# A change to a kernel

A Trainium2 kernel in raw Bass. Each change is traced through the code before it is run; then its result is given, and at the end why.

## The inputs

From the reference program:

~~~python
D_MODEL = 1024
BATCH = 1
SEQ = 256
DEPTH = 1
D_MIX = D_MODEL
ATTN_HEADS = 8
HEAD_DIM = 64
D_ATTN = ATTN_HEADS * HEAD_DIM
CONV_GROUPS = 8
D_CONV = D_MIX - D_ATTN
CONV_WIDTH = 3
IDX_HEADS = 8
IDX_DIM = 64
MAX_TOPK = 256
Q_BLOCK = 128
PEER_HEADS = 8
PEER_KEYS = 128
PEER_EXPERTS = PEER_KEYS * PEER_KEYS
PEER_HALF = 128
PEER_QDIM = 2 * PEER_HALF
PEER_TOPK = 16
EPS = 1e-6
SPLITS = [D_ATTN, D_ATTN, D_ATTN, D_CONV, D_CONV, D_CONV, IDX_HEADS * IDX_DIM, IDX_DIM, IDX_HEADS]
D_IN = sum(SPLITS)
DEPTH_2 = 2
N_Q_HEADS = 8
N_KV_HEADS = 2
ATTN_WIDTH = N_Q_HEADS * HEAD_DIM
KV_WIDTH = N_KV_HEADS * HEAD_DIM
WINDOW = 128
ATTN_BLOCK = 128
GMLP_GROUPS = 4
GMLP_GROUP_DIM = 128
GMLP_WIDTH = GMLP_GROUPS * GMLP_GROUP_DIM
CHUNK = 128
SPLITS_2 = (ATTN_WIDTH, KV_WIDTH, KV_WIDTH, ATTN_WIDTH,
          GMLP_WIDTH, GMLP_WIDTH, GMLP_WIDTH, D_MODEL, D_MODEL)
IN_WIDTH = sum(SPLITS_2)
ALPHA = (2 * DEPTH_2) ** 0.25
BETA = (8 * DEPTH_2) ** -0.25
LN_EPS = 1e-5
def setup_inputs(seed=0):
    out = dict(first_inputs(seed))
    for name, value in second_inputs(seed + 1).items():
        if name != "x":
            out[name + "_2"] = value
    return out
def setup_inputs(seed=0):
    import zlib
    import numpy as np
    out = dict(_drawn_inputs(seed))
    spreads = {}
    factors = {'norm2_w': 3.552,
     'q_norm_w': 8.0,
     'k_norm_w': 8.0,
     'conv_b': 8.0,
     'attn_out_norm_w': 4.049,
     'conv_out_norm_w': 4.512,
     'b_in_2': 8.0,
     'attn_sinks_2': 58.396,
     'gmlp_ln_g_2': 64.0,
     'gmlp_ln_b_2': 64.0,
     'b_spatial_2': 29.177,
     'b_out_2': 3.041}
    for name, (base, spread) in spreads.items():
        noise = np.random.default_rng([zlib.crc32(name.encode()), seed]).standard_normal(out[name].shape)
        drawn = base * np.exp(spread * noise) if base else spread * noise
        out[name] = __import__('jax').numpy.asarray(drawn.astype(out[name].dtype))
    for name, factor in factors.items():
        out[name] = (out[name] * factor).astype(out[name].dtype)
    return out
~~~

## The kernel

This version passes the check below. Parts that the changes do not touch are left out, as marked.

~~~python
from collections import namedtuple
from contextlib import ExitStack
import concourse.bass as bass
from concourse import mybir
ALU = mybir.AluOpType
ACT = mybir.ActivationFunctionType
AX = mybir.AxisListType.X
F32 = mybir.dt.float32
F32R = mybir.dt.float32r
I32 = mybir.dt.int32
U32 = mybir.dt.uint32
P = 128
T = 256
NT = T // P
D = 1024
KC = D // P
# ... lines 17 to 33 left out
ADA_TILES = 6 * D // P
SLOTS, LOW_SLOTS = 14, 6
PAIRS = SLOTS - LOW_SLOTS
AHEAD = 2
EXPERTS = 4
N1W, N2W, B_ADA, CONV_W, CONV_B, ATT_W, CNV_W, Q_W, K_W, COLS = 0, 8, 16, 64, 76, 80, 84, 88, 89, 90
BQ, BK, BUG, BZG, BZA, BGA, BGG, BOUT, LNG, LNB, LCOLS = 0, 4, 5, 9, 13, 17, 25, 33, 41, 49, 57
RV, RVG, RSP, LROWS = 0, 128, 640, 1152
def halves(name, n=512, chunks=KC, width=256):
    return [(name, at, min(width, n - at), chunks) for at in range(0, n, width)]
UNITS_1 = halves("iq") + [("idx", 0, 136, KC)]
for name in ("q", "k", "v", "cc", "cx", "cb"):
    UNITS_1 += halves(name)
UNITS_1 += halves("out", D)
MIX_UNITS = len(UNITS_1)
def queries_of(h):
    return ("wq", h * 2 * KEYS, 2 * KEYS, KC)
def keys_of(h):
    return ("sub", h * 2 * KEYS, 4 * KEYS, 1)
for h in range(0, EXPERT_HEADS, 2):
    UNITS_1 += [queries_of(h)] + ([queries_of(1)] if h == 0 else []) + [keys_of(h)] + ([queries_of(h + 1)] if h else [])
UNITS_2 = halves("q") + [("k", 0, P, KC), ("v", 0, P, KC)] + halves("vg") + halves("ug") + halves("zg") + halves("za") + \
    halves("ga", D) + halves("gg", D) + halves("ba", D, HC) + halves("bg", D, HC) + halves("out", D)
N1, N2 = len(UNITS_1), len(UNITS_2)
Piece = namedtuple("Piece", "unit column chunks place")
def pieces(units):
    out, place = [], 0
    for n, (name, at, width, chunks) in enumerate(units):
        for j in range(width // P):
            out.append(Piece(n, j * P, chunks, place))
# ... lines 64 to 70 stand in the diff
HI_2 = "paap" + "a" * 10 + "pa" * 4 + "a" * 40
LO_2 = "p" + "d" * 37 + "p" * 20 + "d" * 4
assert len(LO_1) == len(PIECES_1) and len(LO_2) == len(PIECES_2)
def ada_column(n):
    return n if n >= 2 * KC else n // 2 + (KC if n % 2 == 0 else 0)
def starts(units):
    at = [0]
    for _, _, width, chunks in units:
        at.append(at[-1] + width * chunks)
    return at
AT_1, AT_2 = starts(UNITS_1), starts(UNITS_2)
GROUP = 4
LAYER_STEPS = 32
assert N2 % RING == 0
def groups_of(g):
    sizes = [GROUP] * (PICKS // GROUP)
    if g == NT * EXPERT_HEADS - 1:
        sizes[-1:] = [2, 1, 1]
    at, out = 0, []
    for size in sizes:
        out.append((at, size))
        at += size
    return out
LAST_PICK = NT * EXPERT_HEADS * PICKS - 1
LOW_PICKS = LAST_PICK // SLOTS * SLOTS
assert LAST_PICK % SLOTS < PAIRS
# ... lines 97 to 101 left out
class Chain:
    def __init__(self, eng, sem, spare=None):
        self.eng, self.sem, self.base, self.n, self.spare = eng, sem, 0, 0, spare
# ... lines 105 to 111 left out
    def link(self, ins):
        self.mark(ins)
        self.wait()
# ... lines 115 to 120 left out
def build(nc, a, out):
    ctx = ExitStack()
    with ctx:
        def sb(name, shape, dt=F32):
            return ctx.enter_context(nc.sbuf_tensor(name, shape, dt))
        def sem(name):
            return ctx.enter_context(nc.semaphore(name))
# ... lines 128 to 131 left out
        low_pairs = sb("low_pairs", [P, LOW_SLOTS, 2 * D])
        rows = sb("rows", [P, PAIRS, 2 * D])
# ... lines 134 to 139 left out
        cols = sb("cols", [P, COLS])
        lcol = sb("lcol", [P, LAYERS, LCOLS])
        mod = sb("mod", [P, 48])
        gain = sb("gain", [P, KC])
        eps = sb("eps", [P, 2])
        ident = sb("ident", [P, P])
        ones = sb("ones", [P, P])
        mean = sb("mean", [P, P])
        blk = sb("blk", [P, P])
        rstd = sb("rstd", [P, T])
        smax = sb("smax", [P, NT, HEADS])
        ssum = sb("ssum", [P, NT, HEADS])
        ssink = sb("ssink", [P, NT, HEADS])
        warm = sb("warm", [P, 1])
        ystat = sb("ystat", [P, NT, 2])
        top8 = sb("top8", [P, NT, 8])
        bn = sb("bn", [P, NT, 6])
        mv = sb("mv", [P, NT, 2])
        flat = rows[:, :, :].rearrange("p r d -> p (r d)")
        class Area:
            def __init__(self, ap, at=0):
                self.ap, self.at = ap, at
            def take(self, n):
                self.at += n
                assert self.at <= self.ap.shape[1]
                return self.ap[:, self.at - n:self.at]
        r1 = Area(flat)
        ada = r1.take(ADA_RING * D).rearrange("p (s d) -> p s d", s=ADA_RING)
        cbc = r1.take(D)
        sq = r1.take(KC * T).rearrange("p (c t) -> p c t", t=T)
        p_buf = [r1.take(HEADS * P), r1.take(HEADS * T)]
        pt_buf = [r1.take(HEADS * P), r1.take(HEADS * T)]
        cc = r1.take(HC * T).rearrange("p (c t) -> p c t", t=T)
        ytok = r1.take(NT * 512).rearrange("p (n f) -> p n f", n=NT)
        w1 = Area(work[:, :])
        iqT = w1.take(HC * T).rearrange("p (c t) -> p c t", t=T)
        ikT = w1.take(T)
        iw = w1.take(NT * HEADS).rearrange("p (n h) -> p n h", n=NT)
        qn = w1.take(HC * T).rearrange("p (c t) -> p c t", t=T)
        kn = w1.take(HC * T).rearrange("p (c t) -> p c t", t=T)
        v1 = w1.take(NT * 512).rearrange("p (n f) -> p n f", n=NT)
        score = [w1.take(P), w1.take(T)]
        left = [w1.take(P), w1.take(T)]
        keep = [w1.take(P), w1.take(T)]
        u = w1.take(HC * (T + 2)).rearrange("p (c t) -> p c t", t=T + 2)
        cb = w1.take(HC * T).rearrange("p (c t) -> p c t", t=T)
        yaT = iqT
        relu = p_buf
        w2 = Area(work[:, :])
        w2.take(4096)
        s_all = w2.take(NT * EXPERT_HEADS * 2 * KEYS).rearrange("p (g k) -> p g k", k=2 * KEYS)
        w3 = Area(work[:, :])
        diag = w3.take(PICKS * P).rearrange("p (j q) -> p j q", q=P)
        s_left = w3.take(2 * KEYS).rearrange("p (s k) -> p s k", s=2)
        half_top = w3.take(2 * PICKS).rearrange("p (s k) -> p s k", s=2)
        half_idx = w3.take(2 * PICKS).bitcast(U32).rearrange("p (s k) -> p s k", s=2)
        combo = w3.take(PICKS * PICKS)
        combo_left = w3.take(PICKS * PICKS)
        top = w3.take(PICKS)
        pos = w3.take(PICKS).bitcast(U32)
        place = w3.take(2 * PICKS).bitcast(U32).rearrange("p (s k) -> p s k", s=2)
        hit = w3.take(2 * PICKS * PICKS).rearrange("p (s k n) -> p s k n", s=2, n=PICKS)
        picked = w3.take(2 * PICKS).rearrange("p (s k) -> p s k", s=2)
        expert = [w3.take(PICKS).bitcast(I32) for _ in range(EXPERTS)]
        negtop = w3.take(1)
        gate = [w3.take(PICKS) for _ in range(EXPERTS)]
        gate_sum = [w3.take(1) for _ in range(EXPERTS)]
        gate_inv = [w3.take(1) for _ in range(EXPERTS)]
        dots = [w3.take(PICKS) for _ in range(2)]
        act_dots = [w3.take(PICKS) for _ in range(2)]
# ... lines 210 to 215 stand in the diff
        r4 = Area(flat)
        qT = r4.take(HC * T).rearrange("p (c t) -> p c t", t=T)
        kT = r4.take(T)
        v2 = r4.take(NT * P).rearrange("p (n f) -> p n f", n=NT)
        vg = r4.take(NT * 512).rearrange("p (n f) -> p n f", n=NT)
        p2 = r4.take(HEADS * (P + T))
        p2_buf = [p2[:, 0:HEADS * P], p2[:, HEADS * P:]]
        pt2 = r4.take(HEADS * (P + T))
        pt2_buf = [pt2[:, 0:HEADS * P], pt2[:, HEADS * P:]]
        za = r4.take(HC * T).rearrange("p (c t) -> p c t", t=T)
        ug = r4.take(HC * T).rearrange("p (c t) -> p c t", t=T)
        zg = r4.take(HC * T).rearrange("p (c t) -> p c t", t=T)
        ytok2 = r4.take(NT * 512).rearrange("p (n f) -> p n f", n=NT)
        sgg = p2[:, 0:KC * T].rearrange("p (c t) -> p c t", t=T)
        brow = r4.take(LAYERS * LROWS)[0:1].rearrange("o (l n) -> o l n", l=LAYERS)
        ya2T = qT
        sga = hT
        w4 = Area(work[:, :])
        xb = w4.take(KC * T).rearrange("p (c t) -> p c t", t=T)
        res = w4.take(KC * T).rearrange("p (c t) -> p c t", t=T)
        bias8 = w4.take(HEADS * T).rearrange("p (h k) -> p h k", k=T)
        sq2 = pt2[:, 0:KC * T].rearrange("p (c t) -> p c t", t=T)
        lnv = w4.take(LAYERS * 2 * 512).rearrange("p (l k f) -> p l k f", l=LAYERS, k=2)
        distance = rstd[:, :].bitcast(I32)
        def full(ap):
            return ap.bitcast(F32)
        pj = ctx.enter_context(nc.psum_tensor("pj", [P, 2, 512], F32))
        aux = ctx.enter_context(nc.psum_tensor("aux", [P, 6, 512], F32))
        peer_sum = [aux[:, 2 + 2 * t:4 + 2 * t, :].rearrange("p b n -> p (b n)") for t in range(NT)]
        h2_tok = [pj[:, :, :].rearrange("p b n -> p (b n)"), aux[:, 0:2, :].rearrange("p b n -> p (b n)")]
        x_loaded, c_loaded, cols_loaded, par_loaded = sem("x_loaded"), sem("c_loaded"), sem("cols_loaded"), sem("par_loaded")
# ... lines 247 to 252 stand in the diff
        c_silu = sem("c_silu")
        squares = sem("squares")
        sums = sem("sums")
        h_weighted, rstd_ready, mod_ready = sem("h_weighted"), sem("rstd_ready"), sem("mod_ready")
        std_ready = sem("std_ready")
        h_ready = sem("h_ready")
        h_scaled = sem("h_scaled")
        proj = sem("proj")
        w_hi = {"a": sem("w_hi_act"), "p": sem("w_hi_pool")}
        w_lo = {"d": sem("w_lo_dve"), "p": sem("w_lo_pool")}
        h_split, mix_hi, mix_split = sem("h_split"), sem("mix_hi"), sem("mix_split")
        xh_ready, x_split = sem("xh_ready"), sem("x_split")
        y_hi, y_split, merged_hi, merged_split = sem("y_hi"), sem("y_split"), sem("merged_hi"), sem("merged_split")
        taken_act, taken_dve = sem("taken_act"), sem("taken_dve")
        idx_raw, idx_relu, idx_score, idx_causal, keep_ready = (
            sem("idx_raw"), sem("idx_relu"), sem("idx_score"), sem("idx_causal"), sem("keep_ready"))
        qk_sq, qk_sum, qk_std, qk_ready = sem("qk_sq"), sem("qk_sum"), sem("qk_std"), sem("qk_ready")
        u_ready, conv_y, conv_sq, conv_sum, conv_std, conv_done = (
            sem("u_ready"), sem("conv_y"), sem("conv_sq"), sem("conv_sum"), sem("conv_std"), sem("conv_done"))
        def at(l, per, k):
            return k if l is None else l * per + k
        names = ("logits", "negmax", "probs", "p_turned", "p_out", "summed", "y_ready",
                 "y_sq", "y_std", "y_turned", "y_done", "sink_in", "sink_exp")
# ... lines 276 to 299 left out
        M1, M2 = len(OWN_1), len(OWN_2)
# ... lines 301 to 308 left out
        assert len(SEATS_1) == M1 and len(SEATS_2) == M2
# ... lines 310 to 312 left out
        def chunk_wait(eng, m, l=None):
            if l is None:
                eng.wait_ge(proj, SEATS_1[m][3])
            else:
                eng.wait_ge(proj, l * M2 + (M1 + SEATS_2[m][3]))
# ... lines 318 to 329 left out
        DONE_1 = done(UNITS_1[:MIX_UNITS], ("v",))
        DONE_2 = done(UNITS_2, ("vg",))
        assert DONE_1[-1] == M1 and DONE_2[-1] == M2
# ... lines 333 to 366 left out
        def split_hi(eng, n, l=None):
# ... lines 368 to 371 left out
            if before:
                if l is None:
                    eng.wait_ge(proj, DONE_1[before[-1]])
                else:
                    eng.wait_ge(proj, l * M2 + (M1 + DONE_2[before[-1]]))
            elif l is not None:
                last = [k for k, z in enumerate(plan) if z.place <= plan[n].place - PRING + span][-1]
                eng.wait_ge(proj, l * M2 + (M1 + DONE_2[last] - M2))
# ... lines 380 to 419 left out
        def _(sp):
            sp.dma_start(xT[:, :, :], a["xT"].rearrange("c p t -> p c t")).then_inc(x_loaded, 16)
            def load_ada(n):
                if n >= ADA_RING:
                    sp.wait_ge(ada_used, n - ADA_RING + 1)
                sp.dma_start(ada[:, n % ADA_RING, :], a["w_ada"][ada_column(n)]).then_inc(ada_loaded[n % ADA_RING], 16)
            def load_unit(n):
                sp.dma_start(wring[:, n % RING, 0:AT_1[n + 1] - AT_1[n]], a["w1"][:, AT_1[n]:AT_1[n + 1]]).then_inc(w_loaded[n % RING], 16)
            for n in range(2 * KC):
                load_ada(n)
                if n == UNIT_0_AFTER - 1:
                    load_unit(0)
            for n, (name, at, width, chunks) in enumerate(UNITS_1):
                if n >= RING:
                    was = n - RING
                    if was < MIX_UNITS:
                        split_wait(sp, last_piece(was, PIECES_1))
                        if UNITS_1[was][0] == "idx":
                            sp.wait_ge(proj, DONE_1[last_piece(was, PIECES_1)] + 1)
                    elif UNITS_1[was][0] == "wq":
                        sp.wait_ge(queries, UNITS_1[was][1] // P + 2)
                    else:
                        sp.wait_ge(expert_scores, UNITS_1[was][1] // (2 * KEYS) + 2)
                if n:
# ... lines 444 to 449 stand in the diff
                for n, (name, at, width, chunks) in enumerate(UNITS_2):
                    slot = (N1 + n) % RING
                    if n == 1:
                        sp.wait_ge(pair_loaded[LAST_PICK % SLOTS], 16 * (LAST_PICK // SLOTS + 1))
                        sp.sem_inc(sp_spare)
                    if n >= RING:
                        last = last_piece(n - RING, PIECES_2)
                        if last and PIECES_2[last - 1].unit == n - RING and LO_2[last - 1] != LO_2[last]:
                            split_wait(sp, last - 1, l)
                            sp.sem_inc(sp_spare)
                        split_wait(sp, last, l)
                    else:
                        k = last_piece(n - RING + N2, PIECES_2)
                        who = LO_2[k]
                        sp.wait_ge(w_lo[who], l * LO_2.count(who) + (LO_1.count(who) - LO_2[k + 1:].count(who)))
                    sp.dma_start(wring[:, slot, 0:width * chunks],
                                 a["w2"][bass.ds(l, 1), :, AT_2[n]:AT_2[n + 1]].rearrange("o p n -> (o p) n")).then_inc(w_loaded[slot], 16)
            sp.wait_ge(x_ready, KC * (1 + LAYERS))
            sp.dma_start(out.rearrange("c p t -> p c t"), xT[:, :, :]).then_inc(stored, 16)
            sp.wait_ge(stored, 16)
        @block.gpsimd
        def _(pool):
            chain = Chain(pool, pool_chain)
# ... lines 473 to 476 left out
            pool.memset(mean[:, :], 1.0 / D).then_inc(const_ready, 1)
            chain.link(pool.memset(ident[:, :], 0.0))
            pool.affine_select(out=ident[:, :], in_=ident[:, :], compare_op=ALU.not_equal, fill=1.0, base=0,
                               pattern=[[-1, P]], channel_multiplier=1).then_inc(const_ready, 1)
            chain.link(pool.memset(blk[:, :], 1.0))
# ... lines 482 to 485 left out
            pool.iota(count16[:, :], pattern=[[1, PICKS]], base=0, channel_multiplier=0).then_inc(const_ready, 1)
            pool.memset(u[:, :, 0:2], 0.0).then_inc(const_ready, 1)
            pool.wait_ge(rstd_ready, 1)
            for c in range(KC):
                pool.wait_ge(h_weighted, c + 1)
                pool.tensor_tensor(hT[:, c, :], hT[:, c, :], rstd[:, :], ALU.mult).then_inc(h_scaled, 1)
            for n in range(4, 12):
                split_lo(pool, "p", n)
            for t in range(NT):
                pool.wait_ge(idx_score, t + 1)
                pool.affine_select(out=score[t], in_=score[t], compare_op=ALU.is_ge, fill=LOW, base=t * P,
                                   pattern=[[-1, (t + 1) * P]], channel_multiplier=1).then_inc(idx_causal, 1)
                split_lo(pool, "p", 12 + t)
            for n in range(14, LO_1.rindex("p") + 1):
                split_lo(pool, "p", n)
            pool.wait_ge(par_loaded, 48)
            pool.affine_select(out=wsT[:, :, :], in_=wsT[:, :, :], compare_op=ALU.is_ge, fill=0.0, base=0,
                               pattern=[[0, LAYERS * 4], [1, P]], channel_multiplier=-1).then_inc(const_ready, 1)
            base = 4 + 2 + 4 + 4 + NT
            for c in range(HC):
                pool.wait_ge(taken_act, base + 4 + c + 1)
                pool.tensor_tensor(u[:, c, 2:], u[:, c, 2:], cc[:, c, :], ALU.mult).then_inc(u_ready, 1)
            for g in range(NT * EXPERT_HEADS):
# ... lines 509 to 514 stand in the diff
                        out=pair(n), out_offset=None, in_=a["peer_uv"],
                        in_offset=bass.IndirectOffsetOnAxis(ap=expert[g % EXPERTS][:, j:j + 1], axis=0)) \
                        .then_inc(pair_loaded[n % SLOTS], 16)
            pool.iota(distance, pattern=[[-1, T]], base=P, channel_multiplier=1).then_inc(bias_iota, 1)
            pool.wait_ge(bias_lin, HEADS)
            chain.link(pool.affine_select(out=bias8[:, :, :], in_=bias8[:, :, :], compare_op=ALU.is_ge, fill=MASKED,
                                          base=P, pattern=[[0, HEADS], [-1, T]], channel_multiplier=1))
            pool.affine_select(out=bias8[:, :, :], in_=bias8[:, :, :], compare_op=ALU.is_ge, fill=MASKED,
                               base=-1, pattern=[[0, HEADS], [1, T]], channel_multiplier=-1).then_inc(bias_ready, 1)
            pool.wait_ge(pair_used, LOW_PICKS)
            with pool.Fori(0, LAYERS) as l:
                split_hi(pool, 0, l)
                split_lo(pool, "p", 0, l)
                split_hi(pool, 3, l)
                pool.wait_ge(x_ready, l * KC + KC)
                pool.wait_ge(taken_dve, l * D2 + D1)
                pool.sem_inc(spare)
                for c in range(KC):
                    ins = pool.tensor_scalar(xb[:, c, :], xT[:, c, :], ALPHA, None, ALU.mult)
                    ins.then_inc(xb_ready, 1)
                for n in range(14, 22, 2):
                    split_hi(pool, n, l)
                for n in range(38, 58):
                    split_lo(pool, "p", n, l)
        @block.scalar
        def _(act):
            chain = Chain(act, act_chain)
            act.dma_start(cbc, a["c"].partition_broadcast(P).rearrange("p o d -> p (o d)")).then_inc(c_loaded, 16)
            act.dma_start(cols[:, :], a["cols"]).then_inc(cols_loaded, 16)
            act.wait_ge(c_loaded, 16)
            nc.scalar.activation(cbc, cbc, ACT.Silu).then_inc(c_silu, 1)
# ... lines 546 to 549 left out
            for c in range(KC):
                nc.scalar.activation(hT[:, c, :], xT[:, c, :], ACT.Copy, scale=cols[:, N1W + c:N1W + c + 1]).then_inc(h_weighted, 1)
            act.wait_ge(const_ready, 2)
            act.wait_ge(sums, 1)
            nc.scalar.activation(rstd[:, :], aux[:, 0, 0:T], ACT.Sqrt, bias=eps[:, 0:1], scale=1.0 / D).then_inc(std_ready, 1)
# ... lines 555 to 560 left out
            for c in range(KC):
# ... lines 562 to 565 left out
                for h in (xh, hT):
                    ins = nc.scalar.activation(h[:, c, :], hT[:, c, :], ACT.Identity, bias=mod[:, c:c + 1], scale=gain[:, c:c + 1])
# ... lines 568 to 574 left out
            def take(dst, func=ACT.Copy, l=None, width=T, sq_to=None, **kw):
                m = taken[0]
                taken[0] += 1
                chunk_wait(act, m, l)
                if sq_to is not None:
                    nc.scalar.activation(sq_to, chunk_out(m, l, width), ACT.Square).then_inc(qk_sq, 1)
                nc.scalar.activation(dst, chunk_out(m, l, width), func, **kw).then_inc(taken_act, 1)
# ... lines 582 to 648 left out
            for t in range(NT):
                ts = slice(t * P, (t + 1) * P)
                act.wait_ge(att1["y_turned"], t + 1)
                for c in range(HC):
                    nc.scalar.activation(yaT[:, c, ts], aux[:, 2 + t, c * P:(c + 1) * P], ACT.Copy,
                                         scale=cols[:, ATT_W + c:ATT_W + c + 1]).then_inc(att1["y_done"], 1)
# ... lines 655 to 669 left out
            for t, ts in enumerate(halves_):
                act.wait_ge(sums, 2 + t)
                nc.scalar.activation(rstd[:, ts], aux[:, 2 + t, 0:P], ACT.Sqrt, bias=eps[:, 0:1], scale=1.0 / D).then_inc(std_ready, 1)
            def shift(t):
                for c in range(KC):
                    act.wait_ge(h_scaled, (1 + t) * KC + c + 1)
                    h = hT[:, c, halves_[t]]
                    nc.scalar.activation(h, h, ACT.Identity, bias=mod[:, 3 * KC + c:3 * KC + c + 1]).then_inc(h_ready, 1)
# ... lines 678 to 699 left out
            for h in range(AHEAD + 1):
# ... lines 701 to 704 left out
            for g in range(NT * EXPERT_HEADS):
                for k, (first, size) in enumerate(groups_of(g)):
# ... lines 707 to 714 left out
                    h = g + AHEAD + 1
# ... lines 716 to 719 left out
                if g + AHEAD < NT * EXPERT_HEADS:
                    gate_exps(g + AHEAD)
# ... lines 722 to 812 left out
        def _(pe):
# ... lines 814 to 826 left out
            def input_parts(ready, count, at=0):
                seen = set()
                def chunk_parts(k):
                    if k not in seen:
                        pe.wait_ge(ready, count(k))
                        seen.add(k)
                    return xh[:, at + k, :], xl[:, at + k, :]
                return chunk_parts
            def whole(x, n, l=None, between=None, done=1):
                for _ in range(n):
# ... lines 837 to 845 left out
                    ins.then_inc(proj, done)
            def token_major(x, bias=None, l=None):
                m = chunk[0]
                chunk[0] += NT
                for half in range(2):
                    w = part_pairs(next_pieces(2, l))
                    for t in range(NT):
# ... lines 853 to 860 left out
                        if half == 1:
                            ins.then_inc(proj, 1)
# ... lines 863 to 978 left out
            def sum_pair(t, n):
                pe.wait_ge(diag_ready, n + 1)
                for c in range(KC):
                    ins = mm(peer_sum[t][:, c * P:(c + 1) * P], pair(n)[:, D + c * P:D + (c + 1) * P], diag[:, n % PICKS, :],
# ... lines 983 to 1006 left out
            for h in range(1, AHEAD + 1):
                score_query(h)
                score_keys(h)
            for g in range(NT * EXPERT_HEADS):
                if g == EXPERT_HEADS - AHEAD - 1:
                    pe.wait_ge(scores_out, EXPERT_HEADS)
                    turn_h2(1)
                for k, (first, size) in enumerate(groups_of(g)):
                    for j in range(first, first + size):
                        sum_pair(g // EXPERT_HEADS, g * PICKS + j)
                    h = g + AHEAD + 1
# ... lines 1018 to 1021 left out
            with pe.Fori(0, LAYERS) as l:
# ... lines 1023 to 1039 left out
                ins.then_inc(proj, 1)
# ... lines 1041 to 1063 left out
                        whole(merged, 2, l)
                    for k in range(max(c - 2, 0), c):
                        pe.wait_ge(taken_dve, l * D2 + (D1 + 2 * KC + k + 1))
                        ins = mm(aux[:, 0, 0:T], mean[:, :], res[:, k, :], start=(k == 0), stop=(k == KC - 1))
                ins.then_inc(means, 1)
                for c in range(KC):
                    pe.wait_ge(centred_sq, l * KC + (c + 1))
                    ins = mm(aux[:, 1, 0:T], mean[:, :], sq2[:, c, :], start=(c == 0), stop=(c == KC - 1))
                ins.then_inc(variances, 1)
        @block.vector
        def _(dve):
            v = nc.vector
            spare = dve_spare
            chain = Chain(dve, dve_chain)
            def ada_dots(lo, hi):
                for n in range(lo, hi):
                    dve.wait_ge(ada_loaded[n % ADA_RING], 16 * (n // ADA_RING + 1))
                    tile = ada[:, n % ADA_RING, :]
                    v.tensor_tensor_reduce(tile, tile, cbc, 1.0, 0.0, ALU.mult, ALU.add,
                                           mod[:, ada_column(n):ada_column(n) + 1]).then_inc(ada_used, 1)
            def ada_bias(lo, hi):
                dve.wait_ge(ada_used, hi)
                chain.link(v.tensor_tensor(mod[:, lo:hi], mod[:, lo:hi], cols[:, B_ADA + lo:B_ADA + hi], ALU.add))
# ... lines 1087 to 1092 stand in the diff
                chain.link(v.tensor_scalar(gain[:, :], part(4), 1.0, None, ALU.add))
                chain.link(v.tensor_tensor(gain[:, :], gain[:, :], cols[:, N2W:N2W + KC], ALU.mult))
                for t in range(NT):
                    ts = slice(t * P, (t + 1) * P)
                    dve.wait_ge(std_ready, 2 + t)
                    chain.link(v.reciprocal(rstd[:, ts], rstd[:, ts]))
                    for c in range(KC):
                        v.scalar_tensor_tensor(hT[:, c, ts], xT[:, c, ts], gain[:, c:c + 1], rstd[:, ts], ALU.mult, ALU.mult).then_inc(h_scaled, 1)
            dve.wait_ge(c_silu, 1)
            dve.wait_ge(cols_loaded, 16)
            lowered = [0]
            def low_to(n, l=None):
                for k in range(lowered[0], n):
                    split_lo(dve, "d", k, l)
                lowered[0] = n
            def h_low(c):
                dve.wait_ge(h_ready, c + 1)
                v.tensor_tensor(xl[:, c, :], hT[:, c, :], full(xh[:, c, :]), ALU.subtract).then_inc(h_split, 1)
            dve.wait_ge(const_ready, 3)
            for c in range(KC):
                ada_dots(2 * c, 2 * c + 2)
                if c == 2:
                    dve.wait_ge(std_ready, 1)
                    v.reciprocal(rstd[:, :], rstd[:, :]).then_inc(rstd_ready, 1)
                dve.wait_ge(ada_used, 2 * c + 2)
                v.tensor_scalar(gain[:, c:c + 1], mod[:, KC + c:KC + c + 1], cols[:, B_ADA + KC + c:B_ADA + KC + c + 1], ones[:, 0:1],
                                ALU.add, ALU.add).then_inc(mod_ready, 1)
                v.tensor_tensor(mod[:, c:c + 1], mod[:, c:c + 1], cols[:, B_ADA + c:B_ADA + c + 1], ALU.add).then_inc(mod_ready, 1)
# ... lines 1121 to 1126 left out
            ada_tiles(2 * KC, 3 * KC)
            dve.wait_ge(taken_act, 6)
            for h in range(HEADS):
                for t in range(NT):
                    dve.wait_ge(idx_relu, 2 * t + h // (4 >> t) + 1)
                    w, r = iw[:, t, head1(h):head1(h) + 1], probs(relu, t, h)
                    if h == 0:
                        chain.mark(v.tensor_scalar(score[t], r, w, None, ALU.mult))
                    else:
                        chain.wait(back=1)
                        chain.mark(v.scalar_tensor_tensor(score[t], r, w, score[t], ALU.mult, ALU.add))
            for t in range(NT):
                chain.wait(back=1 - t)
                v.tensor_scalar(score[t], score[t], IDX_SCALE, None, ALU.mult).then_inc(idx_score, 1)
# ... lines 1141 to 1152 left out
            for t in range(NT):
                chain.wait(back=1 - t)
                v.tensor_scalar(keep[t], keep[t], 1.0, -MASKED, ALU.subtract, ALU.mult).then_inc(keep_ready, 1)
            for n, (z, w) in enumerate(((qn, Q_W), (kn, K_W))):
# ... lines 1157 to 1159 left out
                chain.link(v.reciprocal(r, r))
                v.scalar_tensor_tensor(z, z, cols[:, w:w + 1], r, ALU.mult, ALU.mult).then_inc(qk_ready, 1)
            def mask_logits(s, buf, bias, t, l=None):
                for h in range(HEADS):
# ... lines 1164 to 1166 left out
                    chain.mark(v.tensor_tensor_reduce(probs(buf, t, h), logit_bank(t, h), bias(t, h), ATT_SCALE, LOW,
                                                      ALU.add, ALU.max, smax[:, t, h:h + 1]))
# ... lines 1169 to 1171 left out
            ada_dots(3 * KC, 3 * KC + ADA_RING)
            dve.wait_ge(keep_ready, 2)
            for t in range(NT):
                mask_logits(att1, p_buf, lambda t, h: keep[t], t)
                v.tensor_scalar(smax[:, t, :], smax[:, t, :], -1.0, None, ALU.mult).then_inc(att1["negmax"], 1)
                low_to(27 + 2 * t)
            def over_sums(s, y, t, l=None):
                chain.link(v.reciprocal(ssum[:, t, :], ssum[:, t, :]))
                dve.wait_ge(s["summed"], at(l, NT, t + 1))
                return v.tensor_tensor(y[:, t, :].rearrange("p (h d) -> p h d", d=DH),
                                       aux[:, t, :].rearrange("p (h d) -> p h d", d=DH),
                                       ssum[:, t, :].unsqueeze(2).broadcast_to([P, HEADS, DH]), ALU.mult)
            for c in range(HC):
                dve.wait_ge(u_ready, c + 1)
                chain.mark(v.tensor_scalar(cc[:, c, :], u[:, c, 2:T + 2], cols[:, CONV_W + 2 * HC + c:CONV_W + 2 * HC + c + 1],
                                           cols[:, CONV_B + c:CONV_B + c + 1], ALU.mult, ALU.add))
            for tap in (1, 0):
                for c in range(HC):
                    chain.wait(back=HC - 1)
                    chain.mark(v.scalar_tensor_tensor(cc[:, c, :], u[:, c, tap:T + tap], cols[:, CONV_W + tap * HC + c:CONV_W + tap * HC + c + 1],
                                                      cc[:, c, :], ALU.mult, ALU.add))
            low_to(31)
            base = 4 + 2 + 4 + 4 + NT
            for c in range(HC):
                dve.wait_ge(taken_act, base + 8 + c + 1)
                chain.wait(back=HC - 1 - c)
                v.tensor_tensor(cc[:, c, :], cc[:, c, :], cb[:, c, :], ALU.mult).then_inc(conv_y, 1)
            for t in range(NT):
                dve.wait_ge(att1["probs"], (t + 1) * HEADS)
                chain.link(over_sums(att1, ytok, t))
                v.tensor_tensor_reduce(p_buf[t][:, 0:512], ytok[:, t, :], ytok[:, t, :], 1.0, 0.0, ALU.mult, ALU.add,
# ... lines 1203 to 1205 left out
            for t in range(NT):
                dve.wait_ge(att1["y_std"], t + 1)
                chain.link(v.reciprocal(ystat[:, t, 1:2], ystat[:, t, 1:2]))
                v.tensor_scalar(ytok[:, t, :], ytok[:, t, :], ystat[:, t, 1:2], None, ALU.mult).then_inc(att1["y_ready"], 1)
            dve.wait_ge(conv_std, 1)
            chain.link(v.reciprocal(rstd[:, :], rstd[:, :]))
            for c in range(HC):
                v.scalar_tensor_tensor(cc[:, c, :], cc[:, c, :], cols[:, CNV_W + c:CNV_W + c + 1], rstd[:, :], ALU.mult, ALU.mult) \
                    .then_inc(conv_done, 1)
            for t in range(NT):
                ts = slice(t * P, (t + 1) * P)
                dve.wait_ge(mix_hi, t + 1)
                v.tensor_tensor(xl[:, 0:HC, ts], yaT[:, :, ts], full(xh[:, 0:HC, ts]), ALU.subtract).then_inc(mix_split, 1)
            for c in range(HC):
                dve.wait_ge(mix_hi, NT + c + 1)
                v.tensor_tensor(xl[:, HC + c, :], cc[:, c, :], full(xh[:, HC + c, :]), ALU.subtract).then_inc(mix_split, 1)
            late = 4 * KC
            ada_dots(3 * KC + ADA_RING, late)
            for c in range(KC):
                if c in (2, 4):
                    low_to(33 + c)
                m = M1 - KC + c
                chunk_wait(dve, m)
# ... lines 1229 to 1246 stand in the diff
                n = len(lists)
                for half in range(2):
                    hs = slice(8 * half, 8 * half + 8)
                    for k, (src, rest, values, index) in enumerate(lists):
                        if half:
                            chain.wait(back=2 * (n - 1) - k)
                        chain.mark(v.max(values[:, hs], rest if half else src))
                    for k, (src, rest, values, index) in enumerate(lists):
                        chain.wait(back=n - 1 + (k if half == 0 else 0))
                        chain.mark(v.max_index(index[:, hs], values[:, hs], rest if half else src))
                        if half == 0:
                            chain.mark(v.match_replace(rest, values[:, hs], src, LOW))
                chain.wait()
            def route_halves(g):
                if g == 0:
                    dve.wait_ge(early_scores_out, 1)
                else:
                    dve.wait_ge(scores_out, min(g, EXPERT_HEADS - 1) + 1)
                top16(*[(s_all[:, g, s * KEYS:(s + 1) * KEYS], s_left[:, s, :], half_top[:, s, :], half_idx[:, s, :]) for s in range(2)])
            def route_pairs(g):
                chain.link(v.tensor_tensor(combo.rearrange("p (k n) -> p k n", n=PICKS),
                                           half_top[:, 0, :].unsqueeze(2).broadcast_to([P, PICKS, PICKS]),
                                           half_top[:, 1, :].unsqueeze(1).broadcast_to([P, PICKS, PICKS]), ALU.add))
# ... lines 1270 to 1272 left out
                chain.mark(v.tensor_scalar(negtop, top[:, 0:1], -1.0, None, ALU.mult))
            def route_experts(g):
                chain.mark(v.tensor_scalar(place[:, 0, :], pos, 4, None, ALU.logical_shift_right))
                chain.link(v.tensor_scalar(place[:, 1, :], pos, PICKS - 1, None, ALU.bitwise_and))
                rows_ = hit.rearrange("p s k n -> p (s k) n")
                chain.link(v.tensor_tensor(rows_, count16[:, :].unsqueeze(1).broadcast_to([P, 2 * PICKS, PICKS]),
                                           flat2(place).unsqueeze(2).broadcast_to([P, 2 * PICKS, PICKS]), ALU.is_equal))
                chain.link(v.tensor_tensor(hit, hit, half_idx.unsqueeze(2).broadcast_to([P, 2, PICKS, PICKS]), ALU.mult))
                chain.link(v.tensor_reduce(flat2(picked), rows_, AX, ALU.add))
                if g >= EXPERTS:
                    dve.wait_ge(pair_used, (g - EXPERTS + 1) * PICKS)
                v.scalar_tensor_tensor(expert[g % EXPERTS], picked[:, 0, :], float(KEYS), picked[:, 1, :], ALU.mult, ALU.add).then_inc(routed, 1)
            def route(g):
                route_halves(g)
                route_pairs(g)
                route_experts(g)
            def dot(g, j):
                n = g * PICKS + j
                dve.wait_ge(pair_loaded[n % SLOTS], 16 * (n // SLOTS + 1))
                row = pair(n)[:, 0:D]
                v.tensor_tensor_reduce(row, row, h2_tok[g // EXPERT_HEADS], 1.0, 0.0, ALU.mult, ALU.add,
                                       dots[g % 2][:, j:j + 1]).then_inc(dotted, 1)
            def weigh(g, k, first, size):
                some = slice(first, first + size)
                dve.wait_ge(dots_act, GROUPS_BEFORE[g] + k + 1)
                v.scalar_tensor_tensor(weight[g % 2][:, some], act_dots[g % 2][:, some], gate_inv[g % EXPERTS], gate[g % EXPERTS][:, some],
                                       ALU.mult, ALU.mult).then_inc(weighted, 1)
            def join(t):
                for c in range(KC):
                    x = xT[:, c, t * P:(t + 1) * P]
# ... lines 1303 to 1309 stand in the diff
                if g % EXPERT_HEADS == 0:
                    dve.wait_ge(h2_turned, t + 1)
                dve.wait_ge(gate_exp, g + 1)
                chain.link(v.reciprocal(gate_inv[g % EXPERTS], gate_sum[g % EXPERTS]))
                for k, (first, size) in enumerate(groups_of(g)):
                    for j in range(first, first + size):
                        dot(g, j)
                    weigh(g, k, first, size)
                    if nxt < NT * EXPERT_HEADS:
                        if k == 0:
                            route_halves(nxt)
                        if k == 1:
                            route_pairs(nxt)
                        if k == 2:
                            route_experts(nxt)
                    elif g == NT * EXPERT_HEADS - 1 and k == 2:
                        dve.wait_ge(bias_iota, 1)
                        for h in range(HEADS):
                            v.tensor_scalar(bias8[:, h, :], distance, -(2.0 ** -(h + 1)) / ATT_SCALE, None, ALU.mult).then_inc(bias_lin, 1)
                if g == EXPERT_HEADS + 1:
                    dve.wait_ge(pair_used, EXPERT_HEADS * PICKS)
                    join(0)
            dve.wait_ge(pair_used, LAST_PICK + 1)
            join(1)
            with dve.Fori(0, LAYERS) as l:
# ... lines 1335 to 1349 left out
                for t in range(NT):
                    taken(6 + t + 1)
                    chain.link(v.bn_stats(bn[:, t, :], vg[:, t, :]))
# ... lines 1353 to 1355 left out
                for t in range(NT):
                    mask_logits(att2, p2_buf, lambda t, h: bias8[:, h, (NT - 1 - t) * P:], t, l)
                    sk = sink[:, bass.ds(l, 1), :].rearrange("p o h -> p (o h)")
                    chain.link(v.tensor_tensor(smax[:, t, :], smax[:, t, :], sk, ALU.max))
                    v.tensor_scalar(smax[:, t, :], smax[:, t, :], -1.0, None, ALU.mult).then_inc(att2["negmax"], 1)
                    dve.wait_ge(att2["negmax"], l * NT + (t + 1))
                    v.tensor_tensor(ssink[:, t, :], smax[:, t, :], sk, ALU.add).then_inc(att2["sink_in"], 1)
                    low_to(16 + 2 * t, l)
                low_to(26, l)
                for t in range(NT):
                    dve.wait_ge(att2["sink_exp"], l * NT + (t + 1))
                    chain.link(v.tensor_tensor(ssum[:, t, :], ssum[:, t, :], ssink[:, t, :], ALU.add))
                    over_sums(att2, ytok2, t, l).then_inc(att2["y_ready"], 1)
                low_to(28, l)
                for t in range(NT):
                    dve.wait_ge(vn_std, l * NT + (t + 1))
                    chain.link(v.reciprocal(mv[:, t, 1:2], mv[:, t, 1:2]))
                    chain.link(v.tensor_scalar(vg[:, t, :], vg[:, t, :], mv[:, t, 0:1], mv[:, t, 1:2], ALU.subtract, ALU.mult))
                    chain.link(v.tensor_tensor(vg[:, t, :], vg[:, t, :], lnv[:, bass.ds(l, 1), 0, :].rearrange("p o f -> p (o f)"), ALU.mult))
                    v.tensor_tensor(vg[:, t, :], vg[:, t, :], lnv[:, bass.ds(l, 1), 1, :].rearrange("p o f -> p (o f)"), ALU.add) \
                        .then_inc(vn_ready, 1)
                taken(8 + 8)
                chain.link(v.tensor_tensor(ug.rearrange("p c t -> p (c t)"), ug.rearrange("p c t -> p (c t)"), zg.rearrange("p c t -> p (c t)"), ALU.mult))
                low_to(32, l)
                taken(8 + 12)
                for t in range(NT):
                    ts = slice(t * P, (t + 1) * P)
                    dve.wait_ge(att2["y_turned"], l * NT + (t + 1))
                    v.tensor_tensor(ya2T[:, :, ts], aux[:, 2 + t, :].rearrange("p (c q) -> p c q", q=P), za[:, :, ts], ALU.mult) \
                        .then_inc(att2["y_done"], 1)
                for t in range(NT):
                    ts = slice(t * P, (t + 1) * P)
                    dve.wait_ge(mixed, l * NT + (t + 1))
                    v.tensor_tensor(ug[:, :, ts], aux[:, 4 + t, :].rearrange("p (c q) -> p c q", q=P), ug[:, :, ts], ALU.mult) \
# ... lines 1390 to 1395 left out
                for c in range(2 * KC):
# ... lines 1397 to 1399 left out
                    v.tensor_tensor(gate_, chunk_out(m, l), gate_, ALU.mult).then_inc(taken_dve, 1)
                    if c >= KC:
                        dve.wait_ge(taken_dve, l * D2 + (D1 + c + 1))
                        v.tensor_tensor(sga[:, c % KC, :], sga[:, c % KC, :], gate_, ALU.add).then_inc(gated, 1)
# ... lines 1404 to 1408 left out
                for c in range(KC):
# ... lines 1410 to 1414 left out
                    v.scalar_tensor_tensor(res[:, c, :], chunk_out(m, l), col(BOUT + c), xb[:, c, :], ALU.add, ALU.add).then_inc(taken_dve, 1)
# ... lines 1416 to 1419 left out
                chain.link(v.reciprocal(rstd[:, :], rstd[:, :]))
                for c in range(KC):
                    v.scalar_tensor_tensor(res[:, c, :], res[:, c, :], col(LNG + c), rstd[:, :], ALU.mult, ALU.mult).then_inc(ln_scaled, 1)
            chain.leave(LAYERS)
def kernel(**inputs):
# ... lines 1425 to 1445 left out
    arrays = {
        "xT": x["x"][0].T.reshape(KC, P, T),
        "c": x["c"],
        "w_ada": x["w_ada"].T.reshape(ADA_TILES, P, D),
# ... lines 1450 to 1454 left out
        "cols": np.concatenate([col(x["norm1_w"]), col(x["norm2_w"]), col(x["b_ada"]), col(x["conv_w"].reshape(-1)), col(x["conv_b"]),
                                col(x["attn_out_norm_w"][order1]), col(x["conv_out_norm_w"]),
                                col(np.concatenate([x["q_norm_w"]] * 2)), col(np.concatenate([x["k_norm_w"]] * 2))], 1),
        "w2": np.stack([units(UNITS_2, {n: cut(w2[l], n, z) for n, z in dict(k=P, v=P, vg=512, ug=512, zg=512, za=512, ga=D, gg=D).items()} | {
# ... lines 1459 to 1463 left out
        "lcol": np.stack([np.concatenate([col(z) for z in (b2[l][order], b2[l][512:640], cut(b2[l], "ug", 512), cut(b2[l], "zg", 512),
                                                           cut(b2[l], "za", 512), cut(b2[l], "ga", D), cut(b2[l], "gg", D),
# ... lines 1466 to 1476 left out
    return done.results[0]["out_T"].reshape(D, T).T.reshape(1, T, D)
~~~

## The check

Each version is built for the chip and then run in the instruction-level simulator with its race detector on. The run must end, and the outputs must be finite and agree with the reference within bounds. A version can fail by a data race, a semaphore race, a deadlock, NaN or inf, wrong values, a read of memory that it has not written, or a refusal by the build. The simulator fills memory that was never written with NaN and refuses most reads of bytes that still belong to an earlier tile.

## Change 1, to the kernel above

~~~diff
--- before.py
+++ after.py
@@ -64,7 +64,7 @@
             place += 1
         place += name == "idx"
     return out, -(-place // PRING) * PRING
-ADA_AFTER = {3: range(16, 21), 6: (21, 22), 7: (23, 24), 8: (25, 26), 9: (27, 28), 18: range(29, 40), 22: range(40, 48)}
+ADA_AFTER = {3: range(16, 21), 6: (21, 22), 7: (23, 24), 8: (25, 26), 9: (27, 28), 18: range(29, 40), }
 PIECES_1, SPAN_1 = pieces(UNITS_1[:MIX_UNITS])
 PIECES_2, SPAN_2 = pieces(UNITS_2)
 LO_1 = "d" * 4 + "p" * 17 + "d" * 16
@@ -210,6 +210,9 @@
         weight = [w3.take(PICKS) for _ in range(2)]
         assert w3.at <= 4096
         count16 = sb("count16", [P, PICKS], I32)
+        last_ada = low_pairs[:, 2:, :].rearrange("p s d -> p (s d)").rearrange("p (s d) -> p s d", d=D)
+        LAST_ADA = 5 * KC
+        LAST_ADA_SLOT = PAIRS + 2
         def pair(n):
             k = n % SLOTS
             return rows[:, k, :] if k < PAIRS else low_pairs[:, k - PAIRS, :]
@@ -247,6 +250,7 @@
         w_loaded = [sem(f"w_loaded{s}") for s in range(RING)]
         ada_loaded = [sem(f"ada_loaded{s}") for s in range(ADA_RING)]
         ada_used = sem("ada_used")
+        last_ada_loaded, last_ada_used = sem("last_ada_loaded"), sem("last_ada_used")
         pool_chain, dve_chain, act_chain = sem("pool_chain"), sem("dve_chain"), sem("act_chain")
         pool_spare, dve_spare, sp_spare = sem("pool_spare"), sem("dve_spare"), sem("sp_spare")
         const_ready = sem("const_ready")
@@ -444,6 +448,9 @@
                     load_unit(n)
                 for k in ADA_AFTER.get(n, ()):
                     load_ada(k)
+                if n == MIX_UNITS + 2:
+                    sp.wait_ge(proj, M1)
+                    sp.dma_start(last_ada, a["w_ada"][LAST_ADA:].rearrange("n p d -> p n d")).then_inc(last_ada_loaded, 16)
             sp.wait_ge(queries, 2 * EXPERT_HEADS)
             sp.wait_ge(expert_scores, EXPERT_HEADS)
             with sp.Fori(0, LAYERS) as l:
@@ -509,6 +516,8 @@
                 pool.wait_ge(routed, g + 1)
                 for j in range(PICKS):
                     n = g * PICKS + j
+                    if n == LAST_ADA_SLOT:
+                        pool.wait_ge(last_ada_used, KC)
                     if n >= SLOTS:
                         pool.wait_ge(pair_used, n - SLOTS + 1)
                     pool.indirect_dma_start(
@@ -1087,6 +1096,14 @@
             def ada_tiles(lo, hi):
                 ada_dots(lo, hi)
                 ada_bias(lo, hi)
+            def last_ada_tiles():
+                dve.wait_ge(last_ada_loaded, 16)
+                for c in range(KC):
+                    tile = last_ada[:, c, :]
+                    v.tensor_tensor_reduce(tile, tile, cbc, 1.0, 0.0, ALU.mult, ALU.add,
+                                           mod[:, LAST_ADA + c:LAST_ADA + c + 1]).then_inc(last_ada_used, 1)
+                dve.wait_ge(last_ada_used, KC)
+                chain.link(v.tensor_tensor(mod[:, LAST_ADA:], mod[:, LAST_ADA:], cols[:, B_ADA + LAST_ADA:B_ADA + 6 * KC], ALU.add))
             def part(n):
                 return mod[:, n * KC:(n + 1) * KC]
             def second_norm():
@@ -1229,18 +1246,18 @@
                 if c < KC - 1:
                     v.scalar_tensor_tensor(xT[:, c, :], chunk_out(m), mod[:, 2 * KC + c:2 * KC + c + 1], xT[:, c, :], ALU.mult, ALU.add) \
                         .then_inc(taken_dve, 1)
-                    ada_dots(late + c, late + c + 1)
+                    if c < KC - 2:
+                        ada_dots(late + c, late + c + 1)
                 else:
                     for t in range(NT):
                         ts = slice(t * P, (t + 1) * P)
                         v.scalar_tensor_tensor(xT[:, c, ts], chunk_out(m)[:, ts], mod[:, 2 * KC + c:2 * KC + c + 1], xT[:, c, ts], ALU.mult, ALU.add) \
                             .then_inc(taken_dve if t else early_added, 1)
-            ada_dots(late + KC - 1, late + KC)
+            ada_dots(late + KC - 2, late + KC)
             ada_bias(3 * KC, 5 * KC)
             dve.wait_ge(early_added, 1)
             dve.wait_ge(taken_dve, KC)
             second_norm()
-            ada_tiles(5 * KC, 6 * KC)
             def flat2(ap):
                 return ap.rearrange("p s k -> p (s k)")
             def top16(*lists):
@@ -1303,7 +1320,9 @@
                     ins = v.scalar_tensor_tensor(x, peer_sum[t][:, c * P:(c + 1) * P], mod[:, 5 * KC + c:5 * KC + c + 1], x, ALU.mult, ALU.add)
                     if t:
                         ins.then_inc(x_ready, 1)
-            for g in range(AHEAD):
+            route(0)
+            last_ada_tiles()
+            for g in range(1, AHEAD):
                 route(g)
             for g in range(NT * EXPERT_HEADS):
                 t, nxt = g // EXPERT_HEADS, g + AHEAD
~~~

### Trace

1. The hunks, in order.
 - `ADA_AFTER`: entry 22 (ada tiles 40..47) is dropped from the ring stream.
 - New view `last_ada` over `low_pairs[:, 2:, :]`, with `LAST_ADA = 40` and `LAST_ADA_SLOT = 10`.
 - Two new semaphores, `last_ada_loaded` and `last_ada_used`.
 - SP: after unit `MIX_UNITS + 2`, a wait on `proj` and one DMA of tiles 40..47.
 - Pool: at `n == 10`, a wait for `last_ada_used` of 8.
 - DVE: new `last_ada_tiles`, which reads `last_ada`, `cbc` and `cols` and writes `last_ada` and `mod[:, 40:48]`.
 - DVE: the ada dots of the closing loop are regrouped, and `ada_tiles(5 * KC, 6 * KC)` is removed.
 - DVE: `route(0)`, then `last_ada_tiles()`, then `route(1)`.

2. Does the ring stream still match its consumer? SP loads 0..15, 16..28 through entries 3 to 9, and 29..39 at unit 18. DVE consumes 0..15, 16..23, `ada_dots(3 * KC, 3 * KC + ADA_RING)`, then up to `late = 32`. In the closing loop `c < KC - 2` gives c = 0..5, hence tiles 32..37. Then `ada_dots(late + KC - 2, late + KC)` gives 38 and 39. Forty loads meet forty dots. `ada_bias(3 * KC, 5 * KC)` waits for `ada_used` of 40, which is reached exactly. The last loads, up to 39, need at most `39 - ADA_RING + 1` dots, so the ring does not starve. This closes.

3. Shape and space. `low_pairs` is [128, 6, 2048]. The slice from slot 2 has 4 slots, or 8192 floats, regrouped as 8 tiles of 1024. `a["w_ada"][40:]` is 8 tiles by 128 by 1024, rearranged to `p n d`, the same shape. Nothing new is allocated except two semaphores. The leading dimension on both sides is the 128 partitions and the last dimension is contiguous, so the DMA is ordinary.

4. Does the DMA land on bytes still in use? `low_pairs` is also handed back to the layer phase through `pool.wait_ge(pair_used, LOW_PICKS)`, which suggests that split pieces share it; the aliasing lines are left out. SP waits `proj` of `M1`, and `DONE_1[-1] == M1` says that this count covers the last mix piece. Those increments sit on PE matmuls, which the Trainium skill says complete in program order, so every mix matmul has finished its reads. On the printed lines this closes.

5. Can that wait stall SP for ever? By unit `MIX_UNITS + 2`, all mix units and ada tiles 0..39 have been issued. PE needs only those to reach `M1`, and DVE's takes need `mod` from them. No later SP load is required, so there is no cycle here.

6. Can the new Pool and DVE waits form a cycle? Pool waits `routed` of 1, and DVE gives it in `route(0)`, before `last_ada_tiles`. DVE then waits `last_ada_loaded` of 16, which SP supplies independently of Pool's gathers. It does eight reduces, so `last_ada_used` is 8. Pool issues n = 0..9 without that count and n = 10 with it. This runs through.

7. Does the wait at n = 10 protect `last_ada`? `pair(n)` with `PAIRS = 8` sends n = 8 to `low_pairs` slot 0, n = 9 to slot 1, and n = 10..13 to slots 2..5. The first gather into `last_ada` bytes is thus n = 10. Pool is stopped there until eight reduces have completed, each of which reads and rewrites its own tile. Later n on these slots wait on `pair_used`. The view itself is covered.

8. What else do the moved reduces read? `v.tensor_tensor_reduce(tile, tile, cbc, ...)` reads `cbc` in all eight trips. Where does `cbc` live? `flat = rows[:, :, :].rearrange(...)`, `r1 = Area(flat)`, `ada = r1.take(ADA_RING * D)`, `cbc = r1.take(D)`. So `cbc` occupies floats `ADA_RING * 1024` to `ADA_RING * 1024 + 1023` of `rows`, which is the memory of pair slots 0..7. The takes after `cbc` add 2048 + 3072 + 3072 + 1024 + 1024 floats, and `rows` has 16384, so `ADA_RING` is at most 5. The step from tile 24 to tile 29 in `ADA_AFTER` fits 5. With 5, `cbc` spans 5120..6143, inside pair slot 2 (4096..6143). With any smaller ring it falls in slots 0..2.

9. Is anything between the gather and those reads? Pool's loop reads: `pool.wait_ge(routed, g + 1)`, then per pick the new wait only `if n == LAST_ADA_SLOT`, `pair_used` only `if n >= SLOTS`, then the gather. For g = 0 and n = 0, 1, 2, only `routed >= 1` holds it. `routed` rises on the last instruction of `route_experts(0)`, which DVE issues before `last_ada_tiles`. So the gather of n = 2, `out=pair(2)`, may write over `cbc` while DVE is still reducing tiles 0..7. The wait at n = 10 comes eight gathers later and cannot hold back n = 2.

10. Could another order save it? In the version before, `ada_tiles(5 * KC, 6 * KC)` stood before `route(0)`, and its `ada_bias` waited for all the dots, so `routed` published that every `cbc` read was over. That guarantee has gone. `last_ada_used` orders the reads only with gathers from n = 10 on. `cbc` is not copied elsewhere in the diff, and the gather is a DMA that the DVE queue does not order. The reduces and the gather are unordered whatever their timing. If the gather lands early, expert rows replace silu(c) and the last modulation chunk would also be wrong.

11. The remaining place is `mod[:, 40:48]`. It is read only in `join`, later on DVE, after `chain.link` on the bias add, and that add stands behind a wait for `last_ada_used` of 8. `second_norm` reads `part(4)`, columns 32..39, which `ada_bias(3 * KC, 5 * KC)` finished. Both close.

12. The forecast is a data race on the `cbc` bytes in `rows`: the early pair gather writes them while the moved reduces read them. The missing order holds on every schedule. Wrong values would follow only from particular timing, so the race detector is expected to report first. No deadlock or build refusal was found.

Verdict before the run: it fails with a data race (chance of passing: 4 in 100).

### Result

The version failed with a data race.

~~~text
RaceCondition: Single-core race (core 0)
WRITE(rows) without proper synchronization with prior op READ(rows) which is DVE instruction #321, but this WRITE is only synchronized with DVE instructions through #310. The current op is SDMA packets on SWDGE queue 0 (qPoolDynamic) engines 0,1,2,3,4,5,6,7,8,9,10,11,12,13,14,15 (#2 on engine 0).
Prior Instruction I-9811 : DVE TENSOR_TENSOR_REDUCE out=[dt.float32@low_pairs_set+9216:[[12288, 128], [1, 1024]], dt.float32@mod_set+45:[[48, 128], [1, 1]]] in=[dt.float32@low_pairs_set+9216:[[12288, 128], [1, 1024]], dt.float32@rows_set+5120:[[16384, 128], [1, 1024]], 0, 1] isa_opcode=174 verify=True op_name=TENSOR_TENSOR_REDUCE rd1_en=True subdim=0 shape=CustomDveShape.TTSS imm2=0.0 row=1 perf_max=0 stateful=False 
Current Instruction I-562 :  PL DMACopy out=[dt.float32@rows_set+4096:[[16384, 128], [1, 2048]]] in=[dt.float32@in_peer_uv_set:[[2048, 16384], [1, 2048]], dt.int32@work_set+3490:[[8192, 128], [1, 1]], R[Pool_last_index_560]] queue=qPoolDynamic mode=Copy oob_is_err=True cce_op=AluOpType.bypass single_packet=False ant_dge_precooked=False  update:S[pair_loaded2]+=16
~~~

## Trying a fix

Steps 8 to 10 hold: the gather #2 writes `rows_set+4096`, `pair(2)`, over `cbc` at `rows_set+5120`, which DVE #321 still reads for `mod_set+45`; Pool is ordered only through #310. The wait must precede pick `ADA_RING * D // (2 * D)`, here 2; it then covers `last_ada` too.

~~~diff
--- before.py
+++ after.py
@@ -213,5 +213,5 @@
         last_ada = low_pairs[:, 2:, :].rearrange("p s d -> p (s d)").rearrange("p (s d) -> p s d", d=D)
         LAST_ADA = 5 * KC
-        LAST_ADA_SLOT = PAIRS + 2
+        LAST_ADA_SLOT = ADA_RING * D // (2 * D)
         def pair(n):
             k = n % SLOTS
~~~

The message places `cbc` at float 5120, so `ADA_RING` is 5 and the wait falls at n = 2. Gathers 0 and 1 end at float 4095, on finished ada tiles. Every later gather follows eight completed reduces. Those need only SP's load and `route(0)`, not a gather, so no cycle arises. The remaining risk is a fault in left-out lines that this race hid, which weighs little. Chance of passing: 91 in 100.

The patched version passed the check.

The run confirms that the wait now stands early enough; the patched version was not run on a chip. The patch cures the fault. It gives up part of the overlap: gathers 2 to 9 now also wait for the eight reduces, though of these only n = 2 writes over `cbc`. A buffer of its own for `cbc`, through `sb`, is another place to mend, if SBUF has room; the wait could then stand at n = 10 again. It was not tried.

## Why change 1 failed

Each gather into bytes that the reduces read or write must be ordered after those uses; the rule comes from the code. Before the change `ada_bias` waited for all the dots ahead of `route(0)`, so `routed` covered the `cbc` reads too. A chip could be harmed as well: engines meet only at semaphores in the Trainium skill's big-picture page, and expert rows could replace silu(c).

The trace in hindsight. Steps 8 to 10 decided it, and they hold: the place of `cbc`, the lack of any hold but `routed`, and the lost order. Step 8 left `ADA_RING` at 5 or less; the failing run settled it at 5.

Step 4 rested on left-out aliasing of `low_pairs`, and step 11 on left-out lines for readers of `mod`. The patch leaves the SP load and its `proj` wait alone, and the patched version passed, so the check raised nothing against either. No second fault showed.

To carry over. When work is moved past the semaphore that releases a shared buffer, list every operand of the moved instructions, not only the new tile, and check that some wait, new or old, orders the moved uses before the next write by another engine or DMA into each one's bytes.
